# A change to a kernel

A Trainium2 kernel in Tile. Each change is traced through the code before it is run; then its result is given, and at the end why.

## The inputs

From the reference program:

~~~python
D_MODEL = 1024
BATCH = 1
SEQ = 1024
DEPTH = 2
MIX_WIDTH = D_MODEL
M_HEADS = 4
M_HEAD_DIM = (MIX_WIDTH // 2) // M_HEADS
M_WIDTH = M_HEADS * M_HEAD_DIM
A_HEADS = 8
A_HEAD_DIM = (MIX_WIDTH - M_WIDTH) // A_HEADS
A_WIDTH = A_HEADS * A_HEAD_DIM
D_FF = 4 * D_MODEL
CONV_WIDTH = 5
M_CHUNK = 64
DILATED_PATTERNS = ((128, 1), (512, 4), (2048, 16))
BAND_BLOCK = 64
ROPE_THETA = 10000.0
NORM_EPS = 1e-6
NEG_INF = -1e30
IN_SPLITS = (M_WIDTH, M_WIDTH, M_WIDTH, M_WIDTH, 2 * M_HEADS, 2 * M_HEADS, A_WIDTH, A_WIDTH, A_WIDTH)
IN_WIDTH = 4 * M_WIDTH + 4 * M_HEADS + 3 * A_WIDTH
kernel_name = "hybrid_mlstm_dilated_attn_encoder"
_drawn_inputs = setup_inputs
def setup_inputs(seed: int = 0) -> dict:
    key = jax.random.key(seed)
    ks = jax.random.split(key, 13)
    f32 = jnp.float32
    nrm = lambda k, shape: jax.random.normal(k, shape, f32)
    x = nrm(ks[0], (BATCH, SEQ, D_MODEL))
    norm1_g = 1.0 + 0.02 * nrm(ks[1], (DEPTH, D_MODEL))
    w_in = nrm(ks[2], (DEPTH, D_MODEL, IN_WIDTH)) * D_MODEL ** -0.5
    conv_w = nrm(ks[3], (DEPTH, CONV_WIDTH, 2 * M_WIDTH)) * CONV_WIDTH ** -0.5
    gate_i_b = 0.1 * nrm(ks[4], (DEPTH, 2 * M_HEADS))
    gate_f_b = (jnp.tile(jnp.linspace(3.0, 6.0, M_HEADS, dtype=f32), 2)[None, :]
                + 0.1 * nrm(ks[5], (DEPTH, 2 * M_HEADS)))
    head_norm_g = 1.0 + 0.02 * nrm(ks[6], (DEPTH, M_WIDTH))
    w_out = nrm(ks[7], (DEPTH, MIX_WIDTH, D_MODEL)) * MIX_WIDTH ** -0.5
    norm2_g = 1.0 + 0.02 * nrm(ks[8], (DEPTH, D_MODEL))
    w_up = nrm(ks[9], (DEPTH, D_MODEL, D_FF)) * D_MODEL ** -0.5
    w_down = nrm(ks[10], (DEPTH, D_FF, D_MODEL)) * D_FF ** -0.5
    final_g = 1.0 + 0.02 * nrm(ks[11], (D_MODEL,))
    return {"x": x, "norm1_g": norm1_g, "w_in": w_in, "conv_w": conv_w,
            "gate_i_b": gate_i_b, "gate_f_b": gate_f_b, "head_norm_g": head_norm_g,
            "w_out": w_out, "norm2_g": norm2_g, "w_up": w_up, "w_down": w_down,
            "final_g": final_g}
def setup_inputs(seed=0):
    import zlib
    import numpy as np
    out = dict(_drawn_inputs(seed))
    spreads = {}
    factors = {'norm1_g': 3.377,
     'gate_i_b': 25.262,
     'head_norm_g': 5.574,
     'final_g': 8.077,
     'norm2_g': 3.002}
    for name, (base, spread) in spreads.items():
        noise = np.random.default_rng([zlib.crc32(name.encode()), seed]).standard_normal(out[name].shape)
        drawn = base * np.exp(spread * noise) if base else spread * noise
        out[name] = __import__('jax').numpy.asarray(drawn.astype(out[name].dtype))
    for name, factor in factors.items():
        out[name] = (out[name] * factor).astype(out[name].dtype)
    return out
~~~

## The kernel

This version passes the check below. Parts that the changes do not touch are left out, as marked.

~~~python
import math
import numpy as np
import concourse.bacc as bacc
import concourse.bass as bass
import concourse.tile as tile
from concourse import mybir
from concourse.bass_utils import run_bass_kernel_spmd
from concourse.masks import make_identity
F32 = mybir.dt.float32
F32R = mybir.dt.float32r
AF = mybir.ActivationFunctionType
ALU = mybir.AluOpType
AX = mybir.AxisListType
PSUM = bass.MemoryType.PSUM
P = 128
D = 1024
S = 1024
KD = D // P
HALF = 512
DEPTH = 2
MH = 4
AH = 8
FF = 4096
NFF = FF // P
FCH = 8
NCH = NFF // FCH
NC = S // P
EPS = 1e-6
NEG = -1e30
KSCALE = 1.0 / math.sqrt(128.0)
def bc(ap, shape):
    return ap.to_broadcast(shape)
class Trunk:
    def __init__(self, tc, a, out):
        self.tc = tc
        self.nc = tc.nc
        self.a = a
        self.out = out
    def order(self, pool, tags):
        for tag, w, bufs in tags:
            pool.tile([P, w], F32, name=f"{tag}_", tag=tag, bufs=bufs)
    def tables(self, after):
        with self.tc.issue_after(after.ins):
            self.nc.scalar.preload_act_table_set("natural_log_exp_and_others")
    def ya(self, name, shape=(P, S), dt=F32):
        pool, tag = self.pools[self.L % 2]
        return pool.tile(list(shape), dt, name=name, tag=tag, bufs=KD)
    def yb(self, name, shape=(P, S), dt=F32):
        pool, tag = self.pools[1 - self.L % 2]
        return pool.tile(list(shape), dt, name=name, tag=tag, bufs=KD)
    def wload(self, src):
        raw = self.wp.tile([P, 4, P], F32, name="wr", tag="wr", bufs=3)
        self.nc.sync.dma_start(raw, src)
        return self.wsplit(raw)
    def wsplit(self, raw):
        nc = self.nc
        with self.tc.high_priority(400):
            wh = self.wp.tile([P, 4, P], F32R, name="wh", tag="wh", bufs=3)
            nc.scalar.copy(wh, raw)
            wl = self.wp.tile([P, 4, P], F32R, name="wl", tag="wl", bufs=3)
            nc.gpsimd.tensor_tensor(out=wl, in0=raw, in1=wh.bitcast(F32), op=ALU.subtract)
        return wh, wl
    def mm3(self, ps, w, j, xhl, t, start, stop):
        wh, wl = w
        xh, xl = xhl
        sl = slice(t * HALF, (t + 1) * HALF)
        nc = self.nc
        nc.tensor.matmul(ps, wh[:, j, :], xh[:, sl], start=start, stop=False)
        nc.tensor.matmul(ps, wh[:, j, :], xl[:, sl], start=False, stop=False)
        nc.tensor.matmul(ps, wl[:, j, :], xh[:, sl], start=False, stop=stop)
    def pj2(self):
        return [self.pj.tile([P, HALF], F32, name="pj", tag="pj", bufs=3) for _ in range(2)]
    def sumsq(self, acc, x, t, first):
        nc = self.nc
        sl = slice(t * HALF, (t + 1) * HALF)
        if first:
            nc.scalar.activation(acc[:, sl], x, AF.Square)
        else:
            sq = self.nrm.tile([P, HALF], F32, name="sq", tag="sq", bufs=2)
            nc.scalar.activation(sq, x, AF.Square)
            (nc.gpsimd, nc.vector)[t].tensor_tensor(out=acc[:, sl], in0=acc[:, sl], in1=sq, op=ALU.add)
    def rsqrt(self, r, v, tmp):
        nc = self.nc
        nc.scalar.activation(r, v, AF.Ln)
        nc.scalar.activation(r, r, AF.Exp, scale=-0.5)
        nc.vector.scalar_tensor_tensor(out=tmp, in0=r, scalar=-0.5, in1=r, op0=ALU.mult, op1=ALU.mult)
        nc.vector.tensor_tensor(out=tmp, in0=tmp, in1=v, op=ALU.mult)
        nc.vector.scalar_tensor_tensor(out=r, in0=tmp, scalar=1.5, in1=r, op0=ALU.add, op1=ALU.mult)
    def rms_half(self, r, acc, t):
        nc = self.nc
        sl = slice(t * HALF, (t + 1) * HALF)
        ps = self.pj.tile([P, HALF], F32, name="pj", tag="pj", bufs=3)
        nc.tensor.matmul(ps, self.ones, acc[:, sl], start=True, stop=True)
        v = self.nrm.tile([P, HALF], F32, name="sq", tag="sq", bufs=2)
        nc.scalar.activation(v, ps, AF.Identity, scale=1.0 / D, bias=self.eps)
        tmp = self.nrm.tile([P, HALF], F32, name="sq", tag="sq", bufs=2)
        self.rsqrt(r[:, sl], v, tmp)
    def rms(self, acc):
        nc = self.nc
        r = self.nrm.tile([P, S], F32, name="r", tag="r", bufs=2)
        for t in range(2):
            self.rms_half(r, acc, t)
        return r
    def norm(self, xT, g, order, cuts):
        nc = self.nc
        acc = self.nrm.tile([P, S], F32, name="acc", tag="r", bufs=2)
        hs = [None] * KD
        for d in order:
            hi = self.hlp.tile([P, S], F32R, name="hh", tag="hh", bufs=KD)
            lo = self.yb("hl", dt=F32R)
            for a, b in zip(cuts, cuts[1:]):
                nc.scalar.activation(hi[:, a:b], xT[d][:, a:b], AF.Copy, scale=g[:, d:d + 1])
                nc.vector.scalar_tensor_tensor(out=lo[:, a:b], in0=xT[d][:, a:b], scalar=g[:, d:d + 1],
                                               in1=hi[:, a:b].bitcast(F32), op0=ALU.mult, op1=ALU.subtract)
            for t in range(2):
                self.sumsq(acc, xT[d][:, t * HALF:(t + 1) * HALF], t, d == order[0])
            hs[d] = hi, lo
        return hs, acc
    def evac_r(self, out, ps, r, t):
        with self.tc.high_priority(400):
            self.nc.vector.tensor_tensor(out=out, in0=ps, in1=r[:, t * HALF:(t + 1) * HALF], op=ALU.mult)
    def proj(self, L, n, hs):
        ps = self.pj2()
        for i in range(2):
            w = self.wload(self.a["w_in"][L, n, :, 4 * i:4 * i + 4])
            for t in range(2):
                for j in range(4):
                    k = 4 * i + j
                    self.mm3(ps[t], w, j, hs[k], t, k == 0, k == KD - 1)
        return ps
    def gates(self, L, hs, acc, pl, order):
        nc = self.nc
        n_ = [0]
        def T():
            n_[0] += 1
            tag, bufs = (("G", 7),)[0]
            return pl.tile([P, S], F32, name=f"g{n_[0]}", tag=tag, bufs=bufs)
        ps = [self.mx.tile([P, HALF], F32, name="ps", tag="s", bufs=2) for _ in range(2)]
        ws = self.ws0 or [self.wload(self.a["w_in"][L, 0, :, 4 * i:4 * i + 4]) for i in range(2)]
        for k in order:
            for t in range(2):
                self.mm3(ps[t], ws[k // 4], k % 4, hs[k], t, k == order[0], k == order[-1])
        self.ws0 = None
        ws = [self.wload(self.a["w_in"][L, 1, :, 4 * i:4 * i + 4]) for i in range(2)]
        self.ahead = self.pj2()
        for t in range(2):
            if t == 1:
                r = self.rms(acc)
            for k in range(KD):
                self.mm3(self.ahead[t], ws[k // 4], k % 4, hs[k], t, k == 0, k == KD - 1)
        rsF, rsB, ngF, ngB = [self.ya("rs") for _ in range(4)]
        for t_, base, col, val in ((rsF, 1.0, 0, 0.0), (rsB, 1.0, P - 1, 0.0),
                                   (ngF, 0.0, 0, NEG), (ngB, 0.0, P - 1, NEG)):
            nc.gpsimd.memset(t_, base)
# ... lines 155 to 179 left out
        MF, MB = y, u
# ... lines 181 to 183 left out
        MT = self.ya("MT")
        nc.scalar.activation(MB, MB, AF.Copy, scale=mB)
        nc.vector.scalar_tensor_tensor(out=MT, in0=MF, scalar=mF, in1=MB, op0=ALU.mult, op1=ALU.add)
        def tiny(w=NC):
            n_[0] += 1
            return pl.tile([P, w], F32, name=f"t{n_[0]}", tag=f"t{n_[0]}")
# ... lines 190 to 215 left out
        nat = self.gnat.tile([P, 3, NC, 8], F32, name="nat", tag="nat", bufs=1)
        for i, src in enumerate((e, w, fl)):
            pt = self.mx.tile([P, NC, 32], F32, name="pt", tag="s", bufs=2)
# ... lines 219 to 222 left out
    def m_proj(self, L, h, hs, r, mp):
        nc = self.nc
        base = 1 + 4 * h
        so = mp.tile([P, S], F32, name="so", tag=f"so{h % 2}", bufs=1)
        ps, self.ahead = self.ahead or self.proj(L, base, hs), None
        for t in range(2):
            self.evac_r(so[:, t * HALF:(t + 1) * HALF], ps[t], r, t)
        qk = []
        for i in range(2):
            ps = self.proj(L, base + 1 + i, hs)
            z = mp.tile([P, S + 4], F32, name="z", tag="z", bufs=3)
# ... lines 234 to 237 left out
            c = mp.tile([P, S], F32, name="c", tag="qk", bufs=4)
# ... lines 239 to 244 left out
        last = None
        for c, eng in zip(qk[::-1], (nc.vector, nc.gpsimd)):
            sg = mp.tile([P, S + 4], F32, name="sg", tag="z", bufs=3)
            if last is None:
                last = nc.scalar.activation(sg[:, 0:S], c, AF.Sigmoid)
            else:
                with self.tc.issue_after(last.ins):
                    last = nc.scalar.activation(sg[:, 0:S], c, AF.Sigmoid)
            eng.tensor_tensor(out=c, in0=c, in1=sg[:, 0:S], op=ALU.mult)
        with self.tc.issue_after(last.ins):
            last = nc.scalar.activation(so, so, AF.Sigmoid)
        self.tables(last)
        ps = self.proj(L, base + 3, hs)
        zv = mp.tile([P, S + 4], F32, name="zv", tag="z", bufs=3)
        for t in range(2):
            self.evac_r(zv[:, t * HALF:(t + 1) * HALF], ps[t], r, t)
        v1 = mp.tile([P, NC, P + 1], F32, name="v1", tag=f"v1{h % 2}", bufs=1)
        nc.gpsimd.memset(v1[:, :, P:P + 1], 1.0)
        for g in range(2):
            pt = self.mx.tile([P, 4, P], F32, name="pt", tag="s", bufs=2)
            for c in range(4):
                nc.tensor.transpose(pt[:, c], zv[:, (4 * g + c) * P:(4 * g + c + 1) * P], self.ident)
            nc.scalar.copy(v1[:, 4 * g:4 * g + 4, 0:P], pt)
        return qk[0], qk[1], so, v1
    def m_head(self, L, h, prj, gt, mp):
        nc = self.nc
        q, k, so, v1 = prj
        MT, inter, nat = gt
        G = lambda nm, shape: mp.tile(shape, F32, name=nm, tag="G", bufs=7)
        E, qi, dec = [], [], []
        for d in range(2):
            row = d * MH + h
            e = G("E", [P, NC, P])
            nc.vector.stream_shuffle(out=e.rearrange("p c t -> p (c t)"), in_=MT, mask=[row] * 32)
            nc.gpsimd.tensor_tensor(out=e, in0=e, in1=self.cm[:, d:d + 1].to_broadcast([P, NC, P]), op=ALU.add)
            nc.vector.tensor_tensor(out=e, in0=nat[:, 0, :, row:row + 1].to_broadcast([P, NC, P]), in1=e,
                                    op=ALU.subtract)
            nc.scalar.activation(e, e, AF.Exp)
            E.append(e)
            x = G("qi", [P, S])
            nc.vector.stream_shuffle(out=x, in_=inter, mask=[row] * 32)
            dc = mp.tile([P, NC], F32, name="dec", tag="dec", bufs=4)
            nc.vector.tensor_copy(dc, x[:, (P - 1 if d == 0 else 0)::P])
            qi.append(x)
            dec.append(dc)
        for d in range(2):
            nc.vector.scalar_tensor_tensor(out=qi[d], in0=q, scalar=KSCALE, in1=qi[d], op0=ALU.mult, op1=ALU.mult)
        kn = G("kn", [P, NC, P])
        for g in range(2):
            pt = self.mx.tile([P, 4, P], F32, name="pt", tag="s", bufs=2)
            for c in range(4):
                nc.tensor.transpose(pt[:, c], k[:, (4 * g + c) * P:(4 * g + c + 1) * P], self.ident)
            nc.scalar.copy(kn[:, 4 * g:4 * g + 4], pt)
        for g in range(2):
            pt = self.mx.tile([P, 4, P], F32, name="pt", tag="s", bufs=2)
            for c in range(4):
                sl = slice((4 * g + c) * P, (4 * g + c + 1) * P)
                nc.tensor.matmul(pt[:, c], k[:, sl], q[:, sl], start=True, stop=True)
            for d in range(2):
                nc.vector.scalar_tensor_tensor(out=E[d][:, 4 * g:4 * g + 4], in0=pt, scalar=KSCALE,
                                               in1=E[d][:, 4 * g:4 * g + 4], op0=ALU.mult, op1=ALU.mult)
        H = [G("H", [P, NC, P + 2])[:, :, 0:P + 1] for d in range(2)]
        C = [None, None]
        pn = [None, None]
        for i in range(NC):
            for d in range(2):
                row = d * MH + h
                c = i if d == 0 else NC - 1 - i
                if i % 3 == 0:
                    pn[d] = self.mx.tile([P, 3, P + 1], F32, name="pn", tag="o", bufs=2)
                ps = pn[d][:, i % 3]
                nc.tensor.matmul(ps, E[d][:, c], v1[:, c], start=True, stop=i == 0)
                if i > 0:
                    nc.tensor.matmul(ps, qi[d][:, c * P:(c + 1) * P], C[d], start=False, stop=True)
                if i % 3 == 2 or i == NC - 1:
                    n = i % 3 + 1
                    dst = H[d][:, c - n + 1:c + 1] if d == 0 else H[d][:, c:c + n][:, ::-1]
                    nc.scalar.copy(dst, pn[d][:, :n])
                if i < NC - 1:
                    wv = mp.tile([P, P + 1], F32, name="wv", tag="wv", bufs=3)
                    nc.scalar.activation(wv, v1[:, c], AF.Copy, scale=nat[:, 1, c, row:row + 1])
                    pk = self.mx.tile([P, P + 1], F32, name="pk", tag="t", bufs=1)
                    nc.tensor.matmul(pk, kn[:, c], wv, start=True, stop=True)
                    Cn = mp.tile([P, P + 1], F32, name="C", tag=f"C{d}", bufs=2)
                    if i == 0:
                        nc.vector.tensor_copy(Cn, pk)
                    else:
                        nc.vector.scalar_tensor_tensor(out=Cn, in0=C[d], scalar=dec[d][:, c:c + 1],
                                                       in1=pk, op0=ALU.mult, op1=ALU.add)
                    C[d] = Cn
        return H
    def m_tail(self, L, h, prj, gt, H, mp):
        nc = self.nc
        so, nat = prj[2], gt[2]
        for d in range(2):
            row = d * MH + h
            den = mp.tile([P, NC], F32, name="den", tag="den", bufs=2)
            nc.vector.scalar_tensor_tensor(out=den, in0=H[d][:, :, P], scalar=-1.0, in1=H[d][:, :, P],
                                           op0=ALU.mult, op1=ALU.max)
            nc.vector.tensor_tensor(out=den, in0=den, in1=nat[:, 2, :, row], op=ALU.max)
            nc.vector.reciprocal(den, den)
            (nc.vector, nc.gpsimd)[d].tensor_tensor(out=H[d][:, :, 0:P], in0=H[d][:, :, 0:P],
                                                    in1=den.unsqueeze(2).to_broadcast([P, NC, P]), op=ALU.mult)
        hsum = H[0][:, :, 0:P]
        nc.vector.tensor_tensor(out=hsum, in0=hsum, in1=H[1][:, :, 0:P], op=ALU.add)
        sq = H[1][:, :, 0:P]
        nc.scalar.activation(sq, hsum, AF.Square)
        v, rr, tmp = [mp.tile([P, NC], F32, name=f"v{i}", tag=f"v{i}", bufs=2) for i in range(3)]
        nc.vector.tensor_reduce(out=v, in_=sq, axis=AX.X, op=ALU.add)
        nc.vector.tensor_scalar(out=v, in0=v, scalar1=1.0 / P, scalar2=EPS, op0=ALU.mult, op1=ALU.add)
        self.rsqrt(rr, v, tmp)
        nc.vector.tensor_tensor(out=hsum, in0=hsum, in1=rr.unsqueeze(2).to_broadcast([P, NC, P]), op=ALU.mult)
        y = self.ytile(h)
        for g in range(2):
            pt = self.mx.tile([P, 4, P], F32, name="pt", tag="s", bufs=2)
            for c in range(4):
                nc.tensor.transpose(pt[:, c], hsum[:, 4 * g + c], self.ident)
            sl = slice(g * HALF, (g + 1) * HALF)
            nc.vector.scalar_tensor_tensor(out=y[g], in0=pt.rearrange("p c t -> p (c t)"),
                                           scalar=self.hg[:, L, h:h + 1], in1=so[:, sl],
                                           op0=ALU.mult, op1=ALU.mult)
    def ytile(self, k):
        if k % 2 == 0:
            for t in range(2):
                self.Y[k // 4][t].append(self.ya("y", (P, 2, HALF)))
        return [self.Y[k // 4][t][k % 4 // 2][:, k % 2] for t in range(2)]
    def rope(self, ps, tabs, dst, ap):
        nc = self.nc
        swap = [(i + 16) % 32 for i in range(32)]
        for t in range(2):
            sl = slice(t * HALF, (t + 1) * HALF)
            c = ap.tile([P, HALF], F32, name="rc", tag="rp", bufs=3)
            s = ap.tile([P, HALF], F32, name="rs", tag="rp", bufs=3)
            with self.tc.high_priority(400):
                nc.vector.tensor_tensor(out=c, in0=ps[t], in1=tabs[0][:, sl], op=ALU.mult)
                nc.vector.stream_shuffle(out=s, in_=ps[t], mask=swap)
            nc.gpsimd.tensor_tensor(out=s, in0=s, in1=tabs[1][:, sl], op=ALU.mult)
            o, view = dst(t)
            nc.vector.tensor_tensor(out=o, in0=view(c), in1=view(s), op=ALU.add)
    def a_kq(self, L, p, hs, tabs, ap):
        nc = self.nc
        base = 1 + 4 * MH + 3 * p
        W = S + P
        kk = ap.tile([P, W], F32, name="kk", tag=f"kk{p % 2}", bufs=1)
        nc.gpsimd.memset(kk[:, 0:64], 0.0)
        nc.gpsimd.memset(kk[:, S + 64:W], 0.0)
        ps = self.proj(L, base, hs)
        same = lambda x: x
        self.rope(ps, tabs, lambda t: (kk[:, 64 + t * HALF:64 + (t + 1) * HALF], same), ap)
        qq = ap.tile([P, S], F32, name="qq", tag=f"qq{p % 2}", bufs=1)
        ps = self.proj(L, base + 1, hs)
        q4 = qq.rearrange("p (T r i) -> p T i r", T=NC, r=4)
        nat = lambda x: x.rearrange("p (T i r) -> p T i r", T=4, r=4)
        self.rope(ps, tabs, lambda t: (q4[:, 4 * t:4 * t + 4], nat), ap)
        return qq, kk
    def a_v(self, L, p, hs, r, ap):
        nc = self.nc
        W = S + P
        vt = ap.tile([P, W], F32, name="vt", tag="vt", bufs=1)
        nc.gpsimd.memset(vt[:, 0:64], 0.0)
        nc.gpsimd.memset(vt[:, S + 64:W], 0.0)
        ps = self.proj(L, 3 + 4 * MH + 3 * p, hs)
        for t in range(2):
            self.evac_r(vt[:, 64 + t * HALF:64 + (t + 1) * HALF], ps[t], r, t)
        v1 = ap.tile([P, NC + 1, P], F32, name="v1", tag="v1", bufs=1)
        v23 = ap.tile([P, 8, P], F32, name="v23", tag="v23", bufs=1)
        jobs = [(v1, i, vt[:, i * P:(i + 1) * P]) for i in range(NC + 1)]
        jobs += [(v23, 2 * rr + jt, vt[:, 64 + 512 * jt + rr:64 + 512 * (jt + 1):4]) for rr in range(4) for jt in range(2)]
        for lo, n in ((0, 4), (4, 4), (8, 1), (9, 4), (13, 4)):
            pt = self.mx.tile([P, 4, P], F32, name="pt", tag="t", bufs=2)
            for i in range(n):
                nc.tensor.transpose(pt[:, i], jobs[lo + i][2], self.ident)
            dst, j = jobs[lo][0], jobs[lo][1]
            nc.scalar.copy(dst[:, j:j + n], pt[:, :n])
        return v1, v23
    def a_pair(self, p, qk, v, ap):
        nc = self.nc
        (qq, kk), (v1, v23) = qk, v
        y = self.ytile(MH + p)
        p23 = [ap.tile([P, 2, 4, NC, 32], F32, name=f"p23{h}", tag=f"p23{h}", bufs=1) for h in range(2)]
        late = None
        def take1(T, o1, p1s):
            for b in range(2):
                for g in range(4):
                    gp = slice(32 * g, 32 * g + 32)
                    nc.tensor.matmul(o1[gp, T % 4], v1[:, T + b, gp], p1s[g // 2][:, b], start=b == 0, stop=b == 1)
            if T % 4 == 3:
                yv = y[T // 4].rearrange("p (T i r) -> p T r i", T=4, r=4)
                ov = o1.rearrange("p T (r i) -> p T r i", r=4)
                for i in range(4):
                    nc.scalar.copy(yv[:, i], ov[:, i])
        for T in range(NC):
            pss = [self.mx.tile([P, 2, 256], F32, name="ps", tag="s", bufs=2) for _ in range(2)]
            for h in range(2):
                hp = slice(64 * h, 64 * h + 64)
                nc.tensor.matmul(pss[h][:, 1], qq[hp, T * P:(T + 1) * P], kk[hp, T * P:T * P + 256],
                                 start=True, stop=True)
            for h in range(2):
                hp = slice(64 * h, 64 * h + 64)
                for r in range(4):
                    nc.tensor.matmul(pss[h][32 * r:32 * r + 32, 0], qq[hp, T * P + 32 * r:T * P + 32 * r + 32],
                                     kk[hp, 64 + r:64 + S:4], start=True, stop=True)
            if late:
                take1(*late)
            if T % 4 == 0:
                o1 = self.mx.tile([P, 4, P], F32, name="o1", tag="o", bufs=1)
            p1s = []
            for h in range(2):
                sm = ap.tile([P, 2, 256], F32, name="sm", tag="sm", bufs=3)
                nm, l = [ap.tile([P, 1], F32, name=n_, tag=n_, bufs=4) for n_ in ("nm", "l")]
                b0 = 32 * (NC - 1 - T)
                a0 = 480 + 256 * (2 if T == 0 else 0 if T == NC - 1 else 1)
                mk = self.am[:, b0:b0 + 2 * (a0 - b0)].rearrange("p (g w) -> p g w", g=2)[:, :, 0:256]
                nc.vector.tensor_tensor_reduce(out=sm, in0=pss[h], in1=mk, op0=ALU.add, op1=ALU.min, scale=-0.125,
                                               scalar=3e38, accum_out=nm)
                nc.scalar.activation(sm, sm, AF.Exp, scale=-1.0, bias=nm, accum_out=l)
                nc.vector.reciprocal(l, l)
                nc.vector.tensor_scalar(out=sm, in0=sm, scalar1=l, scalar2=None, op0=ALU.mult)
                pt = self.mx.tile([P, 4, P], F32, name="pt", tag="t", bufs=2)
                smf = sm.rearrange("p g w -> p (g w)")
                for i in range(4):
                    nc.tensor.transpose(pt[:, i], smf[:, i * P:(i + 1) * P], self.ident)
                p1 = ap.tile([P, 2, P], F32, name="p1", tag="p1", bufs=4)
                nc.scalar.copy(p1, pt[:, 2:4])
                nc.vector.tensor_copy(p23[h][:, :, :, T], pt[:, 0:2].rearrange("p j (r i) -> p j r i", r=4))
                p1s.append(p1)
            late = T, o1, p1s
        take1(*late)
        for g in range(2):
            o2 = self.mx.tile([P, 2, 256], F32, name="o2", tag="o", bufs=1)
            for rr in range(2):
                r = 2 * g + rr
                for jt in range(2):
                    for g4 in range(4):
                        gp = slice(32 * g4, 32 * g4 + 32)
                        nc.tensor.matmul(o2[gp, rr], v23[:, 2 * r + jt, gp],
                                         p23[g4 // 2][:, jt, r].rearrange("p T i -> p (T i)"),
                                         start=jt == 0, stop=jt == 1)
            for t in range(2):
                yg = y[t].rearrange("p (j r) -> p r j", r=4)[:, 2 * g:2 * g + 2]
                nc.vector.tensor_tensor(out=yg, in0=o2[:, :, t * P:(t + 1) * P], in1=yg, op=ALU.add)
    def layer(self, L, xT):
        tc, nc, a = self.tc, self.nc, self.a
        self.L = L
        order = (0, 1, 2, 3, 4, 5, 6, 7) if L == 0 else (1, 3, 5, 7, 0, 2, 4, 6)
        hs, acc = self.norm(xT, self.g1[:, L], order, (0, S) if L == 0 else (0, HALF, S))
        if L > 0:
            for d in range(KD):
                nc.gpsimd.dma_start(self.xd[:, d], xT[d])
        self.Y = [[[], []], [[], []]]
        with tc.tile_pool(name=f"mx{L}", bufs=1, space=PSUM, reuse_waits="tile") as self.mx:
            with tc.tile_pool(name=f"mp{L}", bufs=1, reuse_waits="tile") as mp:
                self.order(mp, (("z", S + 4, 3), ("so0", S, 1), ("v10", S + NC, 1), ("so1", S, 1),
                                ("v11", S + NC, 1), ("qk", S, 4), ("G", S + 2 * NC, 7)))
                r, gt = self.gates(L, hs, acc, mp, order)
                pend = None
                for h in range(MH):
                    prj = self.m_proj(L, h, hs, r, mp)
                    if pend is not None:
                        self.m_tail(*pend)
                    if h == MH - 1:
                        tabs = [self.ya("tab") for _ in range(2)]
                        for i in range(2):
                            nc.gpsimd.dma_start(tabs[i], a["rope"][:, i])
                            nc.gpsimd.tensor_tensor(out=tabs[i], in0=tabs[i], in1=r, op=ALU.mult)
                    pend = (L, h, prj, gt, self.m_head(L, h, prj, gt, mp), mp)
                self.m_tail(*pend)
        with tc.tile_pool(name=f"ax{L}", bufs=1, space=PSUM, reuse_waits="tile") as self.mx:
            with tc.tile_pool(name=f"ap{L}", bufs=1, reuse_waits="tile") as ap:
                self.order(ap, (("rp", HALF, 3), ("kk0", S + P, 1), ("qq0", S, 1), ("vt", S + P, 1)))
                self.am = ap.tile([P, 1792], F32, name="am", tag="am")
                nc.gpsimd.dma_start(self.am, a["am"])
                qk = self.a_kq(L, 0, hs, tabs, ap)
                for p in range(AH // 2):
                    v = self.a_v(L, p, hs, r, ap)
                    nxt = self.a_kq(L, p + 1, hs, tabs, ap) if p + 1 < AH // 2 else None
                    self.a_pair(p, qk, v, ap)
                    qk = nxt
        with tc.tile_pool(name=f"up{L}", bufs=1, reuse_waits="tile") as self.up:
            self.order(self.up, (("u2", HALF, 4), ("wb", HALF, 4)))
            x2 = [self.yb("x2") for _ in range(KD)]
            for o in range(KD):
                nc.gpsimd.dma_start(x2[o], (a["x"] if L == 0 else self.xd)[:, o])
            early = self.out_early(L, x2)
            with tc.tile_pool(name=f"dn{L}", bufs=1, space=PSUM, reuse_waits="tile") as self.dn:
                acc, op = self.out_proj(early)
                for c in range(NCH):
                    u, op = self.up_proj(L, c, acc, op)
                    op = self.down_proj(L, c, x2, u, op)
        return x2
    def parts(self, src):
        nc = self.nc
        hi, lo = [self.hlp.tile([P, 2, HALF], F32R, name="b", tag="hh", bufs=KD) for _ in range(2)]
        nc.scalar.copy(hi, src)
        nc.vector.tensor_tensor(out=lo, in0=src, in1=hi.bitcast(F32), op=ALU.subtract)
        return hi, lo
    def operand(self, b):
        return [self.parts(x) for x in b]
    def tsum(self, T, a, b, op):
        for j in range(2):
            self.nc.vector.tensor_tensor(out=T[j], in0=a[j], in1=b[j], op=op)
        return self.operand(T)
    def fetch(self, tag, src, m, h):
        if tag == "wa":
            w = [self.wp.tile([P, 4, P], F32, name="wr", tag="wr", bufs=3) for _ in range(3)]
            w.append(self.up.tile([P, 4, P], F32, name="wa", tag="wa"))
        else:
            w = [self.up.tile([P, 4, P], F32, name=tag, tag=tag, bufs=4) for _ in range(4)]
        for q in range(4):
            self.nc.sync.dma_start(w[q], src(q, m, h))
        return w
    def wsum(self, w, out, a, b, op):
        for q in range(4):
            (self.nc.gpsimd, self.nc.vector)[q % 2].tensor_tensor(out=w[out][q], in0=w[a][q], in1=w[b][q], op=op)
    def products(self, ws, parts):
        nc = self.nc
        res = []
        for w in ws:
            self.turn = (self.turn + 1) % 8
            if self.turn < 3 or self.dn is None:
                ps = self.pj.tile([P, HALF], F32, name="pj", tag="pj", bufs=3)
            else:
                ps = self.dn.tile([P, HALF], F32, name="ph", tag="ph", bufs=5)
            wh, wl = self.wsplit(w)
            for k in range(4):
                hi, lo = [x[:, k % 2] for x in parts[k // 2]]
                nc.tensor.matmul(ps, wh[:, k, :], hi, start=k == 0, stop=False)
                nc.tensor.matmul(ps, wh[:, k, :], lo, start=False, stop=False)
                nc.tensor.matmul(ps, wl[:, k, :], hi, start=False, stop=k == 3)
            res.append(ps)
        return res
    def add(self, out, a, b):
        self.nc.vector.tensor_tensor(out=out, in0=a, in1=b, op=ALU.add)
    def seven(self, src, B, op, take, nxt, early=None):
# ... lines 579 to 583 left out
        else:
            w[1, 0] = self.fetch(near, src, 1, 0)
            T = [self.up.tile([P, 2, HALF], F32, name="T", tag="T", bufs=2) for _ in range(2)]
        w[1, 1] = self.fetch(far, src, 1, 1)
        (B11, B12), (B21, B22) = B
        if not early:
            ps = self.products(w[0, 0], op)
        self.wsum(w, (1, 0), (0, 0), (1, 0), ALU.subtract)
        op = self.tsum(T, B22, B12, ALU.subtract)
        if not early:
            take(1, ps)
        ps = self.products(w[1, 0], op)
# ... lines 596 to 598 left out
        ps = self.products(w[1, 0], op)
        op = self.tsum(T, B21, T, ALU.subtract)
        if not early:
            self.wsum(w, (0, 0), (1, 0), (0, 0), ALU.add)
        take(6, ps)
        ps = self.products(w[1, 1], op)
        w[0, 1] = self.fetch(far, src, 0, 1)
        if not early:
            op = self.tsum(T, B12, B11, ALU.subtract)
            take(4, ps)
            ps = self.products(w[0, 0], op)
        op = self.operand(B21)
        take(4 if early else 5, ps)
        ps = self.products(w[0, 1], op)
        self.wsum(w, (1, 0), (0, 1), (1, 0), ALU.subtract)
        op = self.operand(B22)
        take(2, ps)
        ps = self.products(w[1, 0], op)
        op = nxt()
        take(3, ps)
        return op
    def into(self, x2, fin, early=False):
        u2 = [self.up.tile([P, HALF], F32, name="u2", tag="u2", bufs=4) for _ in range(4)]
        u3 = []
        X = lambda m, t, q: x2[2 * q + m][:, t * HALF:(t + 1) * HALF]
        ends = {4: (1, 0), 2: (0, 0), 3: (0, 1), 6 if early else 5: (1, 1)}
        def take(n, ps):
            if n == 7:
                u3.extend(self.up.tile([P, HALF], F32, name="u3", tag="u3", bufs=4) for _ in range(4))
            for q in range(4):
# ... lines 629 to 632 left out
                if n in (6, 7):
                    self.add(u3[q], ps[q], (u2 if n == 7 else u3)[q])
                if n == 6:
                    self.add(u2[q], ps[q], u2[q])
# ... lines 637 to 650 left out
    def out_early(self, L, x2):
# ... lines 652 to 654 left out
        T = [self.nrm.tile([P, 2, HALF], F32, name="T", tag="r", bufs=2) for _ in range(2)]
        acc, seen = [], [0, 0]
        def fin(o, t):
            if not acc:
                acc.append(self.nrm.tile([P, S], F32, name="acc", tag="r", bufs=2))
                self.B = [[[self.ya("B", (P, 2, HALF)) for _ in range(2)] for _ in range(2)] for _ in range(2)]
            x = x2[o][:, t * HALF:(t + 1) * HALF]
            nc.scalar.activation(self.B[o // 4][t][o % 4 // 2][:, o % 2], x, AF.Copy, scale=self.g2[:, L, o:o + 1])
            self.sumsq(acc[0], x, t, seen[t] == 0)
            seen[t] += 1
        take = self.into(x2, fin, True)
        (B11, B12), _ = self.Y
        op = self.operand(B11)
        ps = []
        for q in range(4):
            w = self.wp.tile([P, 4, P], F32, name="wr", tag="wr", bufs=3)
# ... lines 671 to 675 left out
        ps = []
        for q in range(4):
            w = self.wp.tile([P, 4, P], F32, name="wr", tag="wr", bufs=3)
# ... lines 679 to 683 left out
    def out_proj(self, early):
        src, take, rest, acc = early
        op = self.seven(src, self.Y, None, take, lambda: None, rest)
        return acc[0], self.operand(self.B[0][0])
    def up_proj(self, L, c, acc, op):
        nc = self.nc
        u = [[[self.up.tile([P, 2, HALF], F32, name="u", tag="u", bufs=8) for _ in range(2)] for _ in range(2)]
             for _ in range(2)]
        C = lambda m, t, q: u[m][t][q // 2][:, q % 2]
        def out(m, t):
            for x in u[m][t]:
                r = self.r2[:, t * HALF:(t + 1) * HALF].unsqueeze(1).to_broadcast([P, 2, HALF])
                nc.vector.scalar_tensor_tensor(out=x, in0=x, scalar=0.0, in1=r, op0=ALU.max, op1=ALU.mult)
                nc.scalar.activation(x, x, AF.Square)
# ... lines 698 to 719 left out
    def down_proj(self, L, c, x2, u, op):
        last = c + 1 == NCH
        take = self.into(x2, self.final(x2) if last and L == DEPTH - 1 else None)
        return self.seven(lambda q, m, h: self.a["w_down"][L, 2 * c + h, 2 * q + m], u, op, take,
                          lambda: None if last else self.operand(self.B[0][0]))
    def final(self, x2):
        nc = self.nc
        acc, r = [self.nrm.tile([P, S], F32, name=n, tag="r", bufs=2) for n in ("acc", "r")]
        seen = [0, 0]
        def fin(o, t):
            sl = slice(t * HALF, (t + 1) * HALF)
            x = x2[o][:, sl]
            self.sumsq(acc, x, t, seen[t] == 0)
            nc.scalar.activation(x, x, AF.Copy, scale=self.gf[:, o:o + 1])
            seen[t] += 1
            if seen[t] == KD:
                self.rms_half(r, acc, t)
                for o in range(KD):
                    x = x2[o][:, sl]
                    (nc.gpsimd if o % 3 == 2 else nc.vector).tensor_tensor(out=x, in0=x, in1=r[:, sl], op=ALU.mult)
                    nc.sync.dma_start(self.out[:, o, sl], x)
        return fin
    def run(self):
        tc, nc, a = self.tc, self.nc, self.a
        nc.scalar.preload_act_table_set("natural_log_exp_and_others")
        with tc.tile_pool(name="cst", bufs=1) as cp, tc.tile_pool(name="wp", bufs=1) as self.wp, \
                tc.tile_pool(name="hl", bufs=1) as self.hlp, tc.tile_pool(name="yx", bufs=1) as yxp, \
                tc.tile_pool(name="nrm", bufs=1) as self.nrm, tc.tile_pool(name="gnat", bufs=1) as self.gnat, \
                tc.tile_pool(name="pj", bufs=1, space=PSUM) as self.pj:
            self.L, self.pools = 0, ((yxp, "yx"), (self.hlp, "hl"))
            def const(nm, shape):
                t = cp.tile(shape, F32, name=nm, tag=nm)
                nc.gpsimd.dma_start(t, a[nm])
                return t
# ... lines 754 to 766 left out
            self.ident = cp.tile([P, P], F32, name="ident", tag="ident")
            make_identity(nc, self.ident)
            self.ones = cp.tile([P, P], F32, name="ones", tag="ones")
            nc.vector.memset(self.ones, 1.0)
            self.eps = cp.tile([P, 1], F32, name="eps", tag="eps")
# ... lines 772 to 782 left out
    rope = np.stack([np.cos(ang), np.sin(ang) * sgn[:, None]], 1).astype(np.float32)
# ... lines 784 to 796 left out
def w_in_columns():
    mq, mk, mv, mo, mi, mf = 0, 512, 1024, 1536, 2048, 2056
    aq, ak, av = 2064, 2576, 3088
    c = np.arange(P)
    cols = [mi + c % 16]
    for h in range(MH):
        cols += [b + h * P + c for b in (mo, mq, mk, mv)]
    quad, row = c // 32, c % 32
    rot = (quad // 2) * 64 + (row // 16) * 32 + (quad % 2) * 16 + row % 16
    for p in range(AH // 2):
        cols += [ak + p * P + rot, aq + p * P + rot, av + p * P + c]
    return cols
# ... lines 809 to 811 left out
    w_in = f["w_in"][:, :, cat(w_in_columns())]
# ... lines 813 to 828 left out
def kernel(**inputs):
    arrays = arrange(inputs)
    nc = bacc.Bacc("TRN2", target_bir_lowering=False, num_devices=1)
    a = {k: nc.dram_tensor(k, v.shape, mybir.dt.from_np(v.dtype), kind="ExternalInput").ap()
         for k, v in arrays.items()}
    out = nc.dram_tensor("out", (P, KD, S), F32, kind="ExternalOutput").ap()
    with tile.TileContext(nc) as tc:
        Trunk(tc, a, out).run()
    res = run_bass_kernel_spmd(nc, [arrays], core_ids=[0])
    o = np.asarray(res.results[0]["out"])
    return np.ascontiguousarray(o.transpose(1, 0, 2).reshape(D, S).T)[None]
~~~

## The check

Each version is built for the chip and then run in the instruction-level simulator with its race detector on. The run must end, and the outputs must be finite and agree with the reference within bounds. A version can fail by a data race, a semaphore race, a deadlock, NaN or inf, wrong values, a read of memory that it has not written, or a refusal by the build. The simulator fills memory that was never written with NaN and refuses most reads of bytes that still belong to an earlier tile. Tile gives a tile its slot at its first write; tiles of one tag take their slots in the order in which the code first writes them, while other ready work may be reordered; a deadlock over slots is found when the kernel is built. The race detector takes semaphore waits and drains, with what follows from them, as order. Queue order serves between TensorE's matmuls and transposes, except in the row-tile case below; on another engine it does not order a compute instruction's write after an earlier compute instruction's read, whatever the distance. It also counts as data races, when nothing orders them, two engines on one PSUM bank and 32-partition quadrant, reads included; two matmuls from different row tiles of one tiling mode into one bank and quadrant; and two Pool instructions in which different Q7 cores both read or both write the same 16 partitions, the cores being counted from each operand's start partition. A wait on an engine's compute instruction covers its earlier compute instructions. Most reads of SBUF or PSUM bytes last written under another tensor's name are refused, padding included.

## Change 1, to the kernel above

~~~diff
--- before.py
+++ after.py
@@ -1,4 +1,5 @@
 import math
+from contextlib import contextmanager
 import numpy as np
 import concourse.bacc as bacc
 import concourse.bass as bass
@@ -24,6 +25,7 @@
 NFF = FF // P
 FCH = 8
 NCH = NFF // FCH
+FILL = 5
 NC = S // P
 EPS = 1e-6
 NEG = -1e30
@@ -381,31 +383,58 @@
             nc.gpsimd.tensor_tensor(out=s, in0=s, in1=tabs[1][:, sl], op=ALU.mult)
             o, view = dst(t)
             nc.vector.tensor_tensor(out=o, in0=view(c), in1=view(s), op=ALU.add)
-    def a_kq(self, L, p, hs, tabs, ap):
+    @contextmanager
+    def in_order(self):
+        traced = self.nc.cur_bb.bb.instructions
+        start = len(traced)
+        yield
+        last = None
+        for ins in traced[start:]:
+            if ins.engine == mybir.EngineType.PE:
+                if last is not None:
+                    self.tc.add_manual_dep(ins, last.name, mybir.DependencyInfo(
+                        mybir.DependencyClass.NoSync, mybir.DependencyReason.DATA), reason="in_order")
+                last = ins
+    def a_proj(self, L, n, hs, ps):
+        ps += self.pj2()
+        for i in range(2):
+            w = self.wload(self.a["w_in"][L, n, :, 4 * i:4 * i + 4])
+            for t in range(2):
+                for j in range(4):
+                    k = 4 * i + j
+                    self.mm3(ps[t], w, j, hs[k], t, k == 0, k == KD - 1)
+                    if k < KD - 1 or t == 0:
+                        yield
+    def a_qkv(self, L, p, hs, r, tabs, ap, res):
         nc = self.nc
         base = 1 + 4 * MH + 3 * p
         W = S + P
         kk = ap.tile([P, W], F32, name="kk", tag=f"kk{p % 2}", bufs=1)
         nc.gpsimd.memset(kk[:, 0:64], 0.0)
         nc.gpsimd.memset(kk[:, S + 64:W], 0.0)
-        ps = self.proj(L, base, hs)
+        ps = []
+        yield from self.a_proj(L, base, hs, ps)
         same = lambda x: x
         self.rope(ps, tabs, lambda t: (kk[:, 64 + t * HALF:64 + (t + 1) * HALF], same), ap)
+        yield
         qq = ap.tile([P, S], F32, name="qq", tag=f"qq{p % 2}", bufs=1)
-        ps = self.proj(L, base + 1, hs)
+        ps = []
+        yield from self.a_proj(L, base + 1, hs, ps)
         q4 = qq.rearrange("p (T r i) -> p T i r", T=NC, r=4)
         nat = lambda x: x.rearrange("p (T i r) -> p T i r", T=4, r=4)
         self.rope(ps, tabs, lambda t: (q4[:, 4 * t:4 * t + 4], nat), ap)
-        return qq, kk
-    def a_v(self, L, p, hs, r, ap):
-        nc = self.nc
-        W = S + P
+        yield
         vt = ap.tile([P, W], F32, name="vt", tag="vt", bufs=1)
         nc.gpsimd.memset(vt[:, 0:64], 0.0)
         nc.gpsimd.memset(vt[:, S + 64:W], 0.0)
-        ps = self.proj(L, 3 + 4 * MH + 3 * p, hs)
+        ps = []
+        yield from self.a_proj(L, base + 2, hs, ps)
         for t in range(2):
             self.evac_r(vt[:, 64 + t * HALF:64 + (t + 1) * HALF], ps[t], r, t)
+        res += [qq, kk, vt]
+        yield
+    def a_vt(self, vt, ap, fill):
+        nc = self.nc
         v1 = ap.tile([P, NC + 1, P], F32, name="v1", tag="v1", bufs=1)
         v23 = ap.tile([P, 8, P], F32, name="v23", tag="v23", bufs=1)
         jobs = [(v1, i, vt[:, i * P:(i + 1) * P]) for i in range(NC + 1)]
@@ -416,13 +445,17 @@
                 nc.tensor.transpose(pt[:, i], jobs[lo + i][2], self.ident)
             dst, j = jobs[lo][0], jobs[lo][1]
             nc.scalar.copy(dst[:, j:j + n], pt[:, :n])
+            fill(1)
         return v1, v23
-    def a_pair(self, p, qk, v, ap):
-        nc = self.nc
-        (qq, kk), (v1, v23) = qk, v
+    def a_pair(self, p, qkv, ap, more, before):
+        nc = self.nc
+        qq, kk, vt = qkv
         y = self.ytile(MH + p)
         p23 = [ap.tile([P, 2, 4, NC, 32], F32, name=f"p23{h}", tag=f"p23{h}", bufs=1) for h in range(2)]
         late = None
+        def fill(n):
+            for _ in range(n):
+                next(more, None)
         def take1(T, o1, p1s):
             for b in range(2):
                 for g in range(4):
@@ -433,6 +466,24 @@
                 ov = o1.rearrange("p T (r i) -> p T r i", r=4)
                 for i in range(4):
                     nc.scalar.copy(yv[:, i], ov[:, i])
+        def rest(fill):
+            take1(*late)
+            fill(3)
+            for g in range(2):
+                o2 = self.mx.tile([P, 2, 256], F32, name="o2", tag="o", bufs=1)
+                for rr in range(2):
+                    r = 2 * g + rr
+                    for jt in range(2):
+                        for g4 in range(4):
+                            gp = slice(32 * g4, 32 * g4 + 32)
+                            nc.tensor.matmul(o2[gp, rr], v23[:, 2 * r + jt, gp],
+                                             p23[g4 // 2][:, jt, r].rearrange("p T i -> p (T i)"),
+                                             start=jt == 0, stop=jt == 1)
+                for t in range(2):
+                    yg = y[t].rearrange("p (j r) -> p r j", r=4)[:, 2 * g:2 * g + 2]
+                    nc.vector.tensor_tensor(out=yg, in0=o2[:, :, t * P:(t + 1) * P], in1=yg, op=ALU.add)
+                if g == 0:
+                    fill(3)
         for T in range(NC):
             pss = [self.mx.tile([P, 2, 256], F32, name="ps", tag="s", bufs=2) for _ in range(2)]
             for h in range(2):
@@ -444,11 +495,7 @@
                 for r in range(4):
                     nc.tensor.matmul(pss[h][32 * r:32 * r + 32, 0], qq[hp, T * P + 32 * r:T * P + 32 * r + 32],
                                      kk[hp, 64 + r:64 + S:4], start=True, stop=True)
-            if late:
-                take1(*late)
-            if T % 4 == 0:
-                o1 = self.mx.tile([P, 4, P], F32, name="o1", tag="o", bufs=1)
-            p1s = []
+            sms = []
             for h in range(2):
                 sm = ap.tile([P, 2, 256], F32, name="sm", tag="sm", bufs=3)
                 nm, l = [ap.tile([P, 1], F32, name=n_, tag=n_, bufs=4) for n_ in ("nm", "l")]
@@ -460,8 +507,21 @@
                 nc.scalar.activation(sm, sm, AF.Exp, scale=-1.0, bias=nm, accum_out=l)
                 nc.vector.reciprocal(l, l)
                 nc.vector.tensor_scalar(out=sm, in0=sm, scalar1=l, scalar2=None, op0=ALU.mult)
+                sms.append(sm)
+            if late:
+                take1(*late)
+            elif before:
+                before(fill)
+            if T == 0:
+                v1, v23 = self.a_vt(vt, ap, fill)
+            else:
+                fill(FILL)
+            if T % 4 == 0:
+                o1 = self.mx.tile([P, 4, P], F32, name="o1", tag="o", bufs=1)
+            p1s = []
+            for h in range(2):
                 pt = self.mx.tile([P, 4, P], F32, name="pt", tag="t", bufs=2)
-                smf = sm.rearrange("p g w -> p (g w)")
+                smf = sms[h].rearrange("p g w -> p (g w)")
                 for i in range(4):
                     nc.tensor.transpose(pt[:, i], smf[:, i * P:(i + 1) * P], self.ident)
                 p1 = ap.tile([P, 2, P], F32, name="p1", tag="p1", bufs=4)
@@ -469,20 +529,9 @@
                 nc.vector.tensor_copy(p23[h][:, :, :, T], pt[:, 0:2].rearrange("p j (r i) -> p j r i", r=4))
                 p1s.append(p1)
             late = T, o1, p1s
-        take1(*late)
-        for g in range(2):
-            o2 = self.mx.tile([P, 2, 256], F32, name="o2", tag="o", bufs=1)
-            for rr in range(2):
-                r = 2 * g + rr
-                for jt in range(2):
-                    for g4 in range(4):
-                        gp = slice(32 * g4, 32 * g4 + 32)
-                        nc.tensor.matmul(o2[gp, rr], v23[:, 2 * r + jt, gp],
-                                         p23[g4 // 2][:, jt, r].rearrange("p T i -> p (T i)"),
-                                         start=jt == 0, stop=jt == 1)
-            for t in range(2):
-                yg = y[t].rearrange("p (j r) -> p r j", r=4)[:, 2 * g:2 * g + 2]
-                nc.vector.tensor_tensor(out=yg, in0=o2[:, :, t * P:(t + 1) * P], in1=yg, op=ALU.add)
+        for _ in more:
+            pass
+        return rest
     def layer(self, L, xT):
         tc, nc, a = self.tc, self.nc, self.a
         self.L = L
@@ -514,12 +563,16 @@
                 self.order(ap, (("rp", HALF, 3), ("kk0", S + P, 1), ("qq0", S, 1), ("vt", S + P, 1)))
                 self.am = ap.tile([P, 1792], F32, name="am", tag="am")
                 nc.gpsimd.dma_start(self.am, a["am"])
-                qk = self.a_kq(L, 0, hs, tabs, ap)
-                for p in range(AH // 2):
-                    v = self.a_v(L, p, hs, r, ap)
-                    nxt = self.a_kq(L, p + 1, hs, tabs, ap) if p + 1 < AH // 2 else None
-                    self.a_pair(p, qk, v, ap)
-                    qk = nxt
+                qkv = []
+                for _ in self.a_qkv(L, 0, hs, r, tabs, ap, qkv):
+                    pass
+                rest = None
+                with self.in_order():
+                    for p in range(AH // 2 - 1):
+                        nxt = []
+                        rest = self.a_pair(p, qkv, ap, self.a_qkv(L, p + 1, hs, r, tabs, ap, nxt), rest)
+                        qkv = nxt
+                self.a_pair(AH // 2 - 1, qkv, ap, iter(()), rest)(lambda n: None)
         with tc.tile_pool(name=f"up{L}", bufs=1, reuse_waits="tile") as self.up:
             self.order(self.up, (("u2", HALF, 4), ("wb", HALF, 4)))
             x2 = [self.yb("x2") for _ in range(KD)]
~~~

### Trace

1. Hunks in order.
   - Import of `contextmanager`; new constant `FILL = 5`.
   - `in_order` links each traced PE instruction to the PE instruction before it.
   - `a_proj` is `proj` as a generator, using `pj` (3 PSUM slots) and `wr/wh/wl`.
   - `a_qkv` merges `a_kq` with the first half of `a_v`: tags `kk0/1`, `qq0/1`, `vt`, `rp`, reading `tabs` and `r`.
   - `a_vt` keeps the transposes into `v1`, `v23` (tag `t`) and adds `fill(1)`.
   - `a_pair` takes `more` and `before`. Softmax moves ahead of `take1`, with fills after it, and the tail becomes `rest` (tag `o`).
   - `layer` drives pairs 0..2 under `in_order` and pair 3 outside it.

2. Fill counts. One `a_proj` runs 16 `mm3` steps and yields after all but k=7, t=1, so 15 times. `a_qkv` yields once more after each evacuation. K therefore takes `next` 1..16, Q takes 17..32, V takes 33..48. The K rope is traced inside `next` 16. The Q rope, together with its last `mm3`, is inside `next` 32. `vt` is first written in `next` 33.

3. Is the single `vt` slot overwritten too early? `a_vt` reads it at T=0. By its end at most 3+3 fills from `rest` and 5 from `a_vt` have run, which is 11. The memset at `next` 33 is traced later, so the readers precede the new first write. Nothing wrong there.

4. Are `v1`, `v23` and `p23` (one slot each) replaced while pair p's `rest` still needs them? `before(fill)` stands above `v1, v23 = self.a_vt(vt, ap, fill)` and above the copies into `p23`. The closures hold the earlier pair's tiles, and the readers come first in trace order. `kk`/`qq` alternate by `p % 2`, and `rest` reads neither. All are closed by that placement.

5. Direction of the link: `add_manual_dep(ins, last.name, ...)`. `issue_after` draws its edge from the later instruction to the earlier one, so here the later `ins` depends on `last`. PE order becomes trace order, with no cycle from the links themselves. On their own they are harmless, but PE can no longer overtake a blocked instruction.

6. PSUM. `s`: two `pss` per T, read by `tensor_tensor_reduce` before the next T's matmuls. `t`: two slots, evacuated in trace order. `pj`: the next projection's second tile needs the previous first one, whose rope is already traced. `sm` (3 slots): sm of T is transposed in T. `p1` (4 slots): two tiles for `late` and two new. All releases precede the reuse in trace order. Accumulation groups sit in separate banks, or finish their columns before the next `start` in that quadrant, and the Trainium skill's PSUM page says a `first_mm` clears only its bank × quadrants.

7. The generator now moves reads of `tabs` later. Which pool holds `tabs`? `tabs = [self.ya("tab") for _ in range(2)]`, and `ya` gives one tag per layer with `bufs=KD`, that is 8 slots. `ytile` draws from the same tag: at every even k it makes two tiles, `self.ya("y", (P, 2, HALF))`.

8. Count of that tag, in first-write order:
   - `ytile(0)`: 2 tiles, in `m_tail` of head 0.
   - `ytile(2)`: 2 more, in `m_tail` of head 2, called before `tabs` are made.
   - `tabs`: 2, total 6.
   - `ytile(4)`, pair 0: 2, total 8.
   - `ytile(6)`, pair 2: 2, total 10.

   All Y tiles live on until `out_proj`, which passes `self.Y` to `seven`. So pair 2's tiles can take only slots that `tabs` give up. Older tiles such as `MT` and the `rs` group cannot add room beyond 8.

9. When do `tabs` become free? Their last readers are in the last Q rope, that of p=3: `in1=tabs[0][:, sl]` on VectorE and `in1=tabs[1][:, sl]` on Pool. Before the change, `a_kq(L, p + 1, ...)` for p=2 was traced whole before `a_pair(2)`, so both slots were freed by work ahead of pair 2. Now `a_qkv(3)` is `more` inside `a_pair(2)`, and the Q rope waits for `next` 32.

10. Pair 2 by hand.
    - T=0: `before` is pair 1's `rest`, fills 3+3; `a_vt` fills 5; total 11.
    - T=1, 2, 3: 5 each, reaching 16, 21, 26.
    - T=4: `take1(*late)` with T=3 comes before `fill(FILL)`. It runs the matmuls for o1 column 3 and then `nc.scalar.copy(yv[:, i], ov[:, i])`, the first write of y[0] of `ytile(6)`. At 26 steps the Q rope is not traced, so no slot is free and the copy waits. Then the fill reaches 31.
    - T=5: `take1` for T=4 precedes its fill. It is the first write of the new `o1`, tag `o`, `bufs=1`. The old `o1` is still to be read by the blocked copies.
    - Step 32, holding Q's `mm3` k=7, t=1 and the rope, comes only in T=5's fill.

11. Could PE run that `mm3` first? It is traced after `take1(4)`, and `in_order` covers p=0..2, so each PE instruction must follow the one traced before it. The cycle is: `take1(4)` matmul → release of `o1` → scalar copies into y[0] → `tabs` slot → Q rope → Q's last `mm3` → (in_order chain) `take1(4)` matmul. Rope t=0 could run on its own, but rope t=1 reads both `tabs` as well, and its `ps[1]` needs k=7, t=1. No member can go first. A different choice among the 8 slots does not help, since the other six hold live Y tiles.

12. Do pairs 0 and 1 escape? Pair 0's tiles take slots 7 and 8 without needing `tabs`; pair 1 reuses the same tiles through `k % 2`. The trouble is confined to pair 2, and it recurs in layer 1 with the other pool's 8 slots.

13. Remaining places: pair 3 runs with `iter(())`, so its fills do nothing, and its `rest` is called inside the `ap` and `mx` pools. `base + 2` equals `3 + 4 * MH + 3 * p`. `res` and `ps` are extended in place, so the callers see them. No added tag takes space.

14. Weighing: no race or wrong value was found on the way. The slot cycle in pair 2 of layer 0 rests on printed lines and fixed counts (26 and 31 against 32), and holds on every schedule the chain allows. The forecast is a deadlock over slots, found when the kernel is built.

Verdict before the run: it deadlocks (chance of passing: 4 in 100).

### Result

The version deadlocked.

~~~text
DeadlockException: Deadlock detected!
Tile x2_5252 (needed by I-5260, InstDMACopy from kernel.py::580) is waiting for a slot of tag 'hl' of pool 'hl' (bufs=8); all of that tag's slots are held by hl_135, hl_141, hl_151, hl_161, hl_171, hl_181, hl_191, hl_201.
Tile b_5274 (needed by I-5276, InstTensorCopy from kernel.py::591) is waiting for a slot of tag 'hh' of pool 'hl' (bufs=8); all of that tag's slots are held by hh_134, hh_140, hh_150, hh_160, hh_170, hh_180, hh_190, hh_200.
Tile T_5269 (needed by I-5359, InstTensorTensor from kernel.py::598) is waiting for a slot of tag 'r' of pool 'nrm' (bufs=2); all of that tag's slots are held by T_5268, r_311.
Tile wh_5285 (needed by I-5286, InstTensorCopy from kernel.py::61) is waiting for a slot of tag 'wh' (without tag= or offset=, a tile's tag is its name) of pool 'wp' (bufs=3); all of that tag's slots are held by wh_4388, wh_4540, wh_4620.
Tile wr_5339 (needed by I-5340, InstDMACopy from kernel.py::724) is waiting for a slot of tag 'wr' (without tag= or offset=, a tile's tag is its name) of pool 'wp' (bufs=3); all of that tag's slots are held by wr_5282, wr_5301, wr_5320.
Tile y_4016 (needed by I-4448, InstTensorCopy from kernel.py::468) is waiting for a slot of tag 'yx' of pool 'yx' (bufs=8); all of that tag's slots are held by tab_2219, tab_2220, y_1187, y_1188, y_2205, y_2206, y_2668, y_2669.
Tile o1_4467 (needed by I-4510, InstMatmult from kernel.py::463) is waiting for a slot of tag 'o' of pool 'ax0' (bufs=1); all of that tag's slots are held by o1_4175.
If the tiles on a line above must be live at the same time, raise bufs= for their tag or give some of them another tag.
  line 888, in kernel: with tile.TileContext(nc) as tc:
~~~

## Trying a fix

Steps 10 and 11 found it: y_4016, for I-4448, waits on tab_2219 and tab_2220; o1_4467, for I-4510, waits on o1_4175. A repair must trace step 32 before pair 2's T=4 `take1`; `FILL = 7` makes 11 + 3*7 = 32.

~~~diff
--- before.py
+++ after.py
@@ -26,5 +26,5 @@
 FCH = 8
 NCH = NFF // FCH
-FILL = 5
+FILL = 7
 NC = S // P
 EPS = 1e-6
~~~

At pair 2's T=3 the count now reaches 32, so the Q rope and its last matmul precede the first write of `y` in the chain, and both `tabs` slots can be released. Step 33, which rewrites `vt`, still follows `a_vt` in every pair. No tile is added. The margin is exactly zero, and part of the later code was never scheduled, so a hidden second fault remains the main risk; passing is likely. Chance of passing: 85 in 100.

The patched version passed the check.

The run confirms that step 32 now comes early enough in both layers' pair 2; the patched version was not run on a chip. The patch cures the fault for the check. Of the 48 steps, T=6 of pairs 1 and 2 now gets only two and T=7 none, since 11 + 5*7 = 46. "A repair must trace step 32 before pair 2's T=4 `take1`" is too strong. The `take1` called in T=4 leaves only ScalarE copies waiting, and the first PE instruction that waits for them is the matmul of `take1(4)`, called in T=5. Step 32 need only be traced before that call. `FILL = 7` reaches 39 by then, so the margin is seven steps and not zero; by the same count `FILL = 6` would reach 35, which was not run. Giving `tabs` slots of another tag, where SBUF has room, would also remove the wait.

## Why change 1 failed

Tile gives a slot at a tile's first write and frees it only after the last use of the tile that holds it. A reader traced later is harmless while it can still run first; the PE links of `in_order` remove that freedom. Before the change, `a_kq` for pair 3 was traced whole ahead of `a_pair(2)`, and no manual chain bound the PE order.

On a chip. The build stops while the instructions are being ordered, so no program exists and nothing reaches a chip.

The trace in hindsight. The forecast was right. Steps 8 to 11 decided it and hold: eight live tiles in the tag, and fills at 26 and 31 against the needed 32. The patched version bears this out, because changing that one count let the build finish. The recurrence in layer 1, step 12, was not shown by a run, since the first deadlock stopped the build.

To carry over. When a change moves a tile's last reader into a later, interleaved block, count every live tile of that tag and check that the reader, with the work it needs, can still run while the first write needing its slot waits. Where a manual chain fixes an engine's order, the part of that work on that engine must be traced ahead of any chained instruction that depends on that write.
